# Start-up input loading: ordering of the sync queue's activation loads against the vector-parameter loads

A Trainium2 kernel in raw Bass, reviewed for correctness before it was run.

## The reference

~~~python
import math
import jax, jax.numpy as jnp
from jax import lax
import numpy as np
D_MODEL = 2048
BATCH = 1
SEQ = 256
DEPTH = 2
DEC_BATCH = 8
DEC_SEQ = 8
PAST_LEN = 2048
PAGE_SIZE = 128
N_MIXERS = 2
N_CONV_LAYERS = (DEPTH + 1) // 2
N_MLSTM_LAYERS = DEPTH // 2
CONV_WIDTH = 31
CONV_STATE = CONV_WIDTH - 1
N_HEADS = 8
DV_HEAD = D_MODEL // N_HEADS
DQK_HEAD = DV_HEAD // 2
CHUNK = 64
D_FF = -(-8 * D_MODEL // (3 * 256)) * 256
RMS_EPS = 1e-6
LN_EPS = 1e-5
kernel_name = 'hybrid_conformer_conv_mlstm_decoder_step'
def _dense(x, w):
    return jnp.einsum('btd,de->bte', x, w)
def rms_norm(x, g):
    xf = x.astype(jnp.float32)
    y = xf * lax.rsqrt(jnp.mean(xf * xf, axis=-1, keepdims=True) + RMS_EPS)
    return (y * g.astype(jnp.float32)).astype(x.dtype)
def layer_norm(x, g, b):
    xf = x.astype(jnp.float32)
    xc = xf - jnp.mean(xf, axis=-1, keepdims=True)
    var = jnp.mean(xc * xc, axis=-1, keepdims=True)
    y = xc * lax.rsqrt(var + LN_EPS) * g.astype(jnp.float32) + b.astype(jnp.float32)
    return y.astype(x.dtype)
def conv_mixer(x, past_u, w_pw1, b_pw1, w_dw, b_dw, ln_g, ln_b, w_pw2, b_pw2):
    a, g = jnp.split(_dense(x, w_pw1) + b_pw1, 2, axis=-1)
    u = a * jax.nn.sigmoid(g)
    u_full = jnp.concatenate([past_u.astype(u.dtype), u], axis=1)
    y = lax.conv_general_dilated(
        u_full, w_dw[:, None, :], window_strides=(1,), padding='VALID',
        dimension_numbers=('NWC', 'WIO', 'NWC'), feature_group_count=D_MODEL) + b_dw
    y = jax.nn.silu(layer_norm(y, ln_g, ln_b))
    out = _dense(y, w_pw2) + b_pw2
    return out, u_full[:, -CONV_STATE:]
def mlstm_cell(q, k, v, log_i, log_f, C0, n0, m0):
    B, T = q.shape[0], q.shape[1]
    L = math.gcd(T, CHUNK)
    nc = T // L
    def to_chunks(a):
        a = a.reshape((B, nc, L) + a.shape[2:])
        return jnp.swapaxes(jnp.moveaxis(a, 1, 0), 2, 3)
    causal = jnp.tril(jnp.ones((L, L), dtype=bool))
    def step(carry, inp):
        C, n, m = carry
        qb, kb, vb, ib, fb = inp
        b = jnp.cumsum(fb, axis=-1)
        a_inter = b + m[..., None]
        d_intra = b[..., :, None] - b[..., None, :] + ib[..., None, :]
        d_intra = jnp.where(causal, d_intra, -jnp.inf)
        m_t = jnp.maximum(a_inter, jnp.max(d_intra, axis=-1))
        w_inter = jnp.exp(a_inter - m_t)
        s = jnp.einsum('bhtk,bhsk->bhts', qb, kb) * jnp.exp(d_intra - m_t[..., None])
        num = (w_inter[..., None] * jnp.einsum('bhtk,bhkv->bhtv', qb, C)
               + jnp.einsum('bhts,bhsv->bhtv', s, vb))
        den = w_inter * jnp.einsum('bhtk,bhk->bht', qb, n) + jnp.sum(s, axis=-1)
        h = num / jnp.maximum(jnp.abs(den), jnp.exp(-m_t))[..., None]
        m_new = m_t[..., -1]
        g_state = jnp.exp(b[..., -1] + m - m_new)
        g_rows = jnp.exp(b[..., -1:] - b + ib - m_new[..., None])
        kw = kb * g_rows[..., None]
        C_new = g_state[..., None, None] * C + jnp.einsum('bhsk,bhsv->bhkv', kw, vb)
        n_new = g_state[..., None] * n + jnp.sum(kw, axis=2)
        return (C_new, n_new, m_new), h
    (C, n, m), hs = lax.scan(step, (C0, n0, m0), tuple(map(to_chunks, (q, k, v, log_i, log_f))))
    h = jnp.moveaxis(jnp.swapaxes(hs, 2, 3), 0, 1).reshape(B, T, N_HEADS, DV_HEAD)
    return h, C, n, m
def mlstm_mixer(x, C0, n0, m0, w_q, w_k, w_v, w_o, w_i, b_i, w_f, b_f, g_mh, w_out):
    B, T, _ = x.shape
    f32 = jnp.float32
    q = _dense(x, w_q).reshape(B, T, N_HEADS, DQK_HEAD).astype(f32) * (DQK_HEAD ** -0.5)
    k = _dense(x, w_k).reshape(B, T, N_HEADS, DQK_HEAD).astype(f32)
    v = _dense(x, w_v).reshape(B, T, N_HEADS, DV_HEAD).astype(f32)
    log_i = (_dense(x, w_i) + b_i).astype(f32)
    log_f = jax.nn.log_sigmoid((_dense(x, w_f) + b_f).astype(f32))
    o = jax.nn.sigmoid(_dense(x, w_o))
    h, C, n, m = mlstm_cell(q, k, v, log_i, log_f,
                            C0.astype(f32), n0.astype(f32), m0.astype(f32))
    h = h * lax.rsqrt(jnp.mean(h * h, axis=-1, keepdims=True) + RMS_EPS)
    h = h.reshape(B, T, D_MODEL) * g_mh.astype(f32)
    out = _dense(o * h.astype(x.dtype), w_out)
    return out, C.astype(C0.dtype), n.astype(n0.dtype), m.astype(m0.dtype)
def swiglu_ffn(x, w_gate, w_up, w_down):
    return _dense(jax.nn.silu(_dense(x, w_gate)) * _dense(x, w_up), w_down)
def setup_inputs(seed: int = 0) -> dict:
    key = jax.random.key(seed)
    ks = iter(jax.random.split(key, 40))
    def nrm(shape, scale):
        return scale * jax.random.normal(next(ks), shape, jnp.float32)
    D = D_MODEL
    NC, NM = N_CONV_LAYERS, N_MLSTM_LAYERS
    HK = N_HEADS * DQK_HEAD
    HV = N_HEADS * DV_HEAD
    return {
        'x_prompt': nrm((BATCH, SEQ, D), 1.0),
        'x_sample': nrm((DEC_BATCH, DEC_SEQ, D), 1.0),
        'cache_conv': nrm((NC, DEC_BATCH, CONV_STATE, D), 0.5),
        'state_C': nrm((NM, DEC_BATCH, N_HEADS, DQK_HEAD, DV_HEAD), 0.3),
        'state_n': nrm((NM, DEC_BATCH, N_HEADS, DQK_HEAD), 0.3),
        'state_m': nrm((NM, DEC_BATCH, N_HEADS), 0.5),
        'conv_w_pw1': nrm((NC, D, 2 * D), D ** -0.5),
        'conv_b_pw1': nrm((NC, 2 * D), 0.02),
        'conv_w_dw': nrm((NC, CONV_WIDTH, D), CONV_WIDTH ** -0.5),
        'conv_b_dw': nrm((NC, D), 0.02),
        'conv_ln_g': 1.0 + nrm((NC, D), 0.05),
        'conv_ln_b': nrm((NC, D), 0.02),
        'conv_w_pw2': nrm((NC, D, D), D ** -0.5),
        'conv_b_pw2': nrm((NC, D), 0.02),
        'mlstm_w_q': nrm((NM, D, HK), D ** -0.5),
        'mlstm_w_k': nrm((NM, D, HK), D ** -0.5),
        'mlstm_w_v': nrm((NM, D, HV), D ** -0.5),
        'mlstm_w_o': nrm((NM, D, HV), D ** -0.5),
        'mlstm_w_i': nrm((NM, D, N_HEADS), D ** -0.5),
        'mlstm_b_i': -3.0 + nrm((NM, N_HEADS), 0.1),
        'mlstm_w_f': nrm((NM, D, N_HEADS), D ** -0.5),
        'mlstm_b_f': 3.0 + nrm((NM, N_HEADS), 0.1),
        'mlstm_g_norm': 1.0 + nrm((NM, HV), 0.05),
        'mlstm_w_out': nrm((NM, HV, D), HV ** -0.5),
        'ffn_w_gate': nrm((DEPTH, D, D_FF), D ** -0.5),
        'ffn_w_up': nrm((DEPTH, D, D_FF), D ** -0.5),
        'ffn_w_down': nrm((DEPTH, D_FF, D), D_FF ** -0.5),
        'norm_mix_pre': 1.0 + nrm((DEPTH, D), 0.05),
        'norm_mix_post': 1.0 + nrm((DEPTH, D), 0.05),
        'norm_ffn_pre': 1.0 + nrm((DEPTH, D), 0.05),
        'norm_ffn_post': 1.0 + nrm((DEPTH, D), 0.05),
    }
def reference(x_prompt, x_sample, cache_conv, state_C, state_n, state_m,
              conv_w_pw1, conv_b_pw1, conv_w_dw, conv_b_dw, conv_ln_g, conv_ln_b,
              conv_w_pw2, conv_b_pw2,
              mlstm_w_q, mlstm_w_k, mlstm_w_v, mlstm_w_o, mlstm_w_i, mlstm_b_i,
              mlstm_w_f, mlstm_b_f, mlstm_g_norm, mlstm_w_out,
              ffn_w_gate, ffn_w_up, ffn_w_down,
              norm_mix_pre, norm_mix_post, norm_ffn_pre, norm_ffn_post):
    conv_zero = jnp.zeros((BATCH, CONV_STATE, D_MODEL), cache_conv.dtype)
    C_zero = jnp.zeros((BATCH, N_HEADS, DQK_HEAD, DV_HEAD), state_C.dtype)
    n_zero = jnp.zeros((BATCH, N_HEADS, DQK_HEAD), state_n.dtype)
    m_zero = jnp.zeros((BATCH, N_HEADS), state_m.dtype)
    xs = [x_prompt, x_sample]
    conv_new = [[], []]
    C_new, n_new, m_new = [[], []], [[], []], [[], []]
    for i in range(DEPTH):
        j = i // N_MIXERS
        for gi in range(2):
            x = xs[gi]
            h = rms_norm(x, norm_mix_pre[i])
            if i % N_MIXERS == 0:
                past = conv_zero if gi == 0 else cache_conv[j]
                mix, buf = conv_mixer(h, past, conv_w_pw1[j], conv_b_pw1[j], conv_w_dw[j],
                                      conv_b_dw[j], conv_ln_g[j], conv_ln_b[j],
                                      conv_w_pw2[j], conv_b_pw2[j])
                conv_new[gi].append(buf)
            else:
                if gi == 0:
                    C0, n0, m0 = C_zero, n_zero, m_zero
                else:
                    C0, n0, m0 = state_C[j], state_n[j], state_m[j]
                mix, C1, n1, m1 = mlstm_mixer(h, C0, n0, m0, mlstm_w_q[j], mlstm_w_k[j],
                                              mlstm_w_v[j], mlstm_w_o[j], mlstm_w_i[j],
                                              mlstm_b_i[j], mlstm_w_f[j], mlstm_b_f[j],
                                              mlstm_g_norm[j], mlstm_w_out[j])
                C_new[gi].append(C1)
                n_new[gi].append(n1)
                m_new[gi].append(m1)
            x = x + rms_norm(mix, norm_mix_post[i])
            f = swiglu_ffn(rms_norm(x, norm_ffn_pre[i]), ffn_w_gate[i], ffn_w_up[i], ffn_w_down[i])
            xs[gi] = x + rms_norm(f, norm_ffn_post[i])
    return (xs[0], xs[1],
            jnp.stack(conv_new[0]), jnp.stack(conv_new[1]),
            jnp.stack(C_new[0]), jnp.stack(n_new[0]), jnp.stack(m_new[0]),
            jnp.stack(C_new[1]), jnp.stack(n_new[1]), jnp.stack(m_new[1]))
_drawn_inputs = setup_inputs
def setup_inputs(seed=0):
    import zlib
    import numpy as np
    out = dict(_drawn_inputs(seed))
    spreads = {}
    factors = {}
    for name, (base, spread) in spreads.items():
        noise = np.random.default_rng([zlib.crc32(name.encode()), seed]).standard_normal(out[name].shape)
        drawn = base * np.exp(spread * noise) if base else spread * noise
        out[name] = __import__('jax').numpy.asarray(drawn.astype(out[name].dtype))
    for name, factor in factors.items():
        out[name] = (out[name] * factor).astype(out[name].dtype)
    return out
~~~

## The kernel before

This version failed with a semaphore race:

~~~text
SemaphoreRace: SP (I-135) waits for semaphore $111 vec_in >= 16, which can be met by Activation (I-2599) (incremented it to 16) and also by Activation (I-2604) (incremented it to 96): on hardware the wait may pass after either.
~~~

Parts that the change does not touch are left out, as marked.

~~~python
from contextlib import ExitStack
import concourse.bass as bass
from concourse import mybir
ALU = mybir.AluOpType
ACT = mybir.ActivationFunctionType
F32 = mybir.dt.float32
F32R = mybir.dt.float32r
P = 128
BIG = -1.0e30
AHEAD = 3
SLOTS = 4
BANKS = 4
class Phase:
    def __init__(self, name, units, groups, dmas):
        self.name, self.units, self.groups, self.dmas = name, units, groups, dmas
def plan(C, FC, H):
    segs = [24, FC - 24]
    ups = lambda l: [Phase(f"up{l}a", C // 2, segs[0] // 2, 2), Phase(f"down{l}a", segs[0] // 2, C // 4, 2),
                     Phase(f"up{l}b", C // 2, segs[1] // 2, 2), Phase(f"down{l}b", segs[1] // 2, C // 4, 2)]
    order = [Phase("pw1", C // 2, C // 2, 2), Phase("pw2", C // 2, C // 4, 2), *ups(0),
             Phase("qkv", C // 2, H, 3), Phase("o", C // 2, C // 4, 3), Phase("out", C // 2, C // 4, 2), *ups(1)]
    unit = group = landed = 0
# ... lines 23 to 41 left out
):
    _, TP, D = x_prompt.shape
    B, L, _ = x_sample.shape
    TS = B * L
    T = TP + TS
    C = D // P
    _, _, H, DK, DV = state_C.shape
    W = conv_w_dw.shape[1]
    TAIL = W - 1
    DFF = ffn_w_gate.shape[2]
    FC = DFF // P
    assert DK == P and DV == 2 * P and TP == 2 * P and TS <= 64 and C == 2 * H
    RMS_EPS, LN_EPS = 1e-6, 1e-5
    phases, n_units, segs = plan(C, FC, H)
    ph = {p.name: p for p in phases}
    UNSPLIT = ph["pw1"].units * ph["pw1"].groups
    follows = {p.name: q for p, q in zip(phases, phases[1:])}
    PREPS = ["pw1", "pw2", "up0a", "qkv", "out", "up1a", "end"]
# ... lines 60 to 65 left out
    POST_K = [3, 5, 7, 9]
    ROOTS = [0, 2, 3, 4, 6, 7, 9, 10, 12, 13]
    LN_VAR = 3
    M_STEPS = 10
    ctx = ExitStack()
    with ctx:
        def sem(name):
            return ctx.enter_context(nc.semaphore(name))
# ... lines 74 to 78 left out
            where = at[0] if place is None else place[0]
            nxt = (where + size + 31) // 32 * 32
            if place is None:
                at[0] = nxt
            else:
                place[0] = nxt
            return nc.alloc_sbuf_tensor_at(name, list(shape), dt, offset=where)
        x = sb("x", [P, C, T])
        xh = sb("xh", [P, C, T], F32R)
        xl_at = at[0]
        xl = sb("xl", [P, C, T], F32R)
        xg = sb("xg", [P, C, T], place=[at[0] - 2 * C * T * 4])
        assert at[0] % 32 == 0 and (C * T * 4) % 32 == 0
        branch_at = [at[0]]
        branch = sb("branch", [P, C, T])
        raw = sb("raw", [P, SLOTS, 2, 512])
        hi = sb("hi", [P, SLOTS, 2, 512], F32R)
        lo = sb("lo", [P, SLOTS, 2, 512], F32R)
        shared_at = at[0]
        hh = sb("hh", [P, segs[0], T], F32R)
        hl = sb("hl", [P, segs[0], T], F32R)
        shared_end = at[0]
        vrows = sb("vrows", [P, 2, P])
        n_wdw = W * C
        vcol = sb("vcol", [P, 2 * P + n_wdw])
        ident = sb("ident", [P, P])
        ones = sb("ones", [P, P])
        eps = sb("eps", [P, 2])
        rx = sb("rx", [P, T])
        rp = sb("rp", [P, T])
        root = sb("root", [P, T])
        sq = sb("sq", [P, 2, 2, T])
        acc = sb("acc", [P, T])
        accA = sb("accA", [P, T])
        accB = sb("accB", [P, T])
        tA = sb("tA", [P, 2, T])
        tB_at = at[0]
        tB = sb("tB", [P, 2, T])
        w_if = sb("w_if", [P, C, 40])
        n0_rows = sb("n0_rows", [B * H, P])
        b_gate = sb("b_gate", [H, 2])
        m0 = sb("m0", [H, B])
        mask_p = sb("mask_p", [P, TP])
        mask_s = sb("mask_s", [TS, TS])
        seg = sb("seg", [TS, B])
        assert at[0] <= nc.sbuf_usable_end, at[0]
        here = [shared_at]
        u_smp = sb("u_smp", [P, C, B, TAIL + L], place=here)
        u_rows_at = here[0]
        cache_rows = sb("cache_rows", [B // 2 * TAIL, 2, D], place=here)
        u_rows = sb("u_rows", [TS, 2, D], place=[u_rows_at])
        u_prm_at = here[0]
        u_prm = sb("u_prm", [P, C, TAIL + TP], place=here)
        x_rows2 = sb("x_rows2", [TS, D], place=[u_prm_at])
        assert here[0] <= shared_end
        x_rows = sb("x_rows", [P, 2, D], place=[branch_at[0]])
        wdw_rows = sb("wdw_rows", [P, 4, P], place=here)
        u_new = sb("u_new", [P, C, TS], place=here)
        assert here[0] <= shared_end
        spare = [xl_at]
        pair = lambda name, *shape: sb(name, [P, *shape], place=spare)
        u_pair = pair("u_pair", 2, B, TAIL + L)
        w_pair = pair("w_pair", W, 2)
        b_pair = pair("b_pair", 2)
        prod = pair("prod", 2, 2, TS)
        y_pair = pair("y_pair", 2, TS)
        assert here[0] <= shared_end
        here = [shared_at]
        cell = lambda name, shape: sb(name, shape, place=here)
        hn = cell("hn", [P, C, T])
        qT = cell("qT", [P, T])
        kT = cell("kT", [P, T])
        vT = cell("vT", [P, 2, T])
        v_tok = cell("v_tok", [P, 3, DV])
        kw = cell("kw", [P, 3, DK])
        kw_seq = cell("kw_seq", [TS, B, DK])
        prob = cell("prob", [P, 3 * P])
        prob_s = cell("prob_s", [TS, TS])
        rows = cell("rows", [H, 2 * T + TS])
        rows_h = cell("rows_h", [H, 2 * T + TS])
        C0 = cell("C0", [P, B, DV])
        qw_seq = cell("qw_seq", [P, B, TS])
        inter = cell("inter", [TS, DV])
        qn = cell("qn", [P, TS])
        g_state = cell("g_state", [P, B])
        hq = cell("hq", [P, 2, T])
        Cn_prm = cell("Cn_prm", [P, DV + B + 1])
        c_tok = cell("c_tok", [P, 3, H])
        gr_tok = cell("gr_tok", [P, 3, H])
        tC = cell("tC", [P, 2, T])
        n0T = cell("n0T", [P, B * H])
        n_new = cell("n_new", [P, B * H + H])
        assert here[0] <= shared_end, (here[0], shared_end)
        here = [shared_at]
        row = lambda name, n=T: sb(name, [H, n], place=here)
        i_row, f_row, f_abs, f_min, b_row, c_row, keep_row, cut_row, gr_row, cum_row = (
            row(n) for n in ("i_row", "f_row", "f_abs", "f_min", "b_row", "c_row",
                             "keep_row", "cut_row", "gr_row", "cum_row"))
        m_row = sb("m_row", [H, T], place=[tB_at])
        assert here[0] <= shared_at + C * T * 4
        here = [shared_at]
        y_rows = sb("y_rows", [P, 3, D], place=here)
        PS = ctx.enter_context(nc.psum_tensor("PS", [P, 8, 512], F32))
        v_at = {}
        vec_dmas = []
        for k, (name, ap) in enumerate((("mix_pre", norm_mix_pre), ("mix_post", norm_mix_post),
                                        ("ffn_pre", norm_ffn_pre), ("ffn_post", norm_ffn_post))):
            for l in range(2):
                v_at[f"{name}{l}"] = 2 * C * k + C * l
            vec_dmas.append((2 * C * k, 2 * C, 0, ap.rearrange("l (c p) -> (l c) p", p=P)))
        r0 = 0
        for name, ap, n in (("b_pw1", conv_b_pw1, 2 * C), ("b_dw", conv_b_dw, C), ("ln_g", conv_ln_g, C),
                            ("ln_b", conv_ln_b, C), ("b_pw2", conv_b_pw2, C), ("g_mh", mlstm_g_norm, C)):
            v_at[name] = P + r0
            vec_dmas.append((r0, n, 1, ap.rearrange("l (c p) -> (l c) p", p=P)))
            r0 += n
        vec_rows = [P, r0]
        v_at["w_dw"] = 2 * P
        def vec(name, c, n=1):
            return vcol[:, bass.ds(c + v_at[name], n)]
        raw_in = [sem(f"raw_in{s}") for s in range(SLOTS)]
        hi_done, lo_done, units_used = sem("hi_done"), sem("lo_done"), sem("units_used")
        bank_done = sem("bank_done")
        banks_read = sem("banks_read")
        x_in = [sem("x_in0"), sem("x_in1")]
        vec_in, wdw_in, cache_in, gates_in, C0_in = (sem(n) for n in ("vec_in", "wdw_in", "cache_in", "gates_in", "C0_in"))
        consts_ready, vec_turned, vec_ready = sem("consts_ready"), sem("vec_turned"), sem("vec_ready")
        x_turned, cache_turned, cache_ready = sem("x_turned"), sem("cache_turned"), sem("cache_ready")
        prep_scaled, pair_scaled, prep_front, prep_act = sem("prep_scaled"), sem("pair_scaled"), sem("prep_front"), sem("prep_act")
        prep_sq, prep_hi, prep_lo, prep_sum = sem("prep_sq"), sem("prep_hi"), sem("prep_lo"), sem("prep_sum")
        stat_sum, stat_root, stat_inv, ln_step = sem("stat_sum"), sem("stat_root"), sem("stat_inv"), sem("ln_step")
        sums_clear = sem("sums_clear")
        br_out, br_sq, br_acc = sem("br_out"), sem("br_sq"), sem("br_acc")
        up_gate, up_silu, up_prod, up_hi, h_ready = (sem(n) for n in ("up_gate", "up_silu", "up_prod", "up_hi", "h_ready"))
        glu_in, glu_sig, glu_out, conv_step, conv_sq, conv_sum, smp_step, smp_out = (
            sem(n) for n in ("glu_in", "glu_sig", "glu_out", "conv_step", "conv_sq", "conv_sum", "smp_step", "smp_out"))
        u_packed, u_turned, u_copied, u_out = sem("u_packed"), sem("u_turned"), sem("u_copied"), sem("u_out")
        gate_mm, row_dve, row_act, row_turned, row_cols, n0_turned = (
            sem(n) for n in ("gate_mm", "row_dve", "row_act", "row_turned", "row_cols", "n0_turned"))
        masks_ready, w_if_ready = sem("masks_ready"), sem("w_if_ready")
        head_rows, tables, scores, kv_turned = sem("head_rows"), sem("tables"), sem("scores"), sem("kv_turned")
        decay_in, decay_exp, qw_ready, qn_ready = sem("decay_in"), sem("decay_exp"), sem("qw_ready"), sem("qn_ready")
        kw_ready, kw_seq_ready, v_ready, prob_ready = sem("kw_ready"), sem("kw_seq_ready"), sem("v_ready"), sem("prob_ready")
        den_done, den_abs, den_max, den_inv, num_done = (sem(n) for n in ("den_done", "den_abs", "den_max", "den_inv", "num_done"))
        inter_done, inter_ready = sem("inter_done"), sem("inter_ready")
        hq_ready, hq_sq, hq_sum, hq_ln, hq_rs, hn_ready = (
            sem(n) for n in ("hq_ready", "hq_sq", "hq_sum", "hq_ln", "hq_rs", "hn_ready"))
        Cp_done, Cp_read, Cs_done, C_new, n_scaled, n_done = (
            sem(n) for n in ("Cp_done", "Cp_read", "Cs_done", "C_new", "n_scaled", "n_done"))
        o_gate = sem("o_gate")
        C_out, Cp_out, m_out, n_turned, n_copied, y_turned, y_copied, y_out, stored = (
            sem(n) for n in ("C_out", "Cp_out", "m_out", "n_turned", "n_copied", "y_turned", "y_copied", "y_out", "stored"))
        def landed(phase, k, s):
            return phase.landed0 + 16 * phase.dmas * (k + 1)
        def bank_of(group):
            return (group % 2) * BANKS
        def wait_bank(eng, p, g, m):
            if m < BANKS - 1:
                eng.wait_ge(bank_done, g * 3 + (3 * p.group0 + m + 1))
            else:
                eng.wait_ge(units_used, g * p.units + (p.unit0 + p.units))
        def acc_count(p, g, m):
            return g * BANKS + (sq_no[p.name] * (C + 1) + 1 + m)
        def out_count(p, g):
            return g * 3 + sq_no[p.name] * 3 * (C // BANKS)
        def weight_dmas(p, g, j, slot):
            pair = lambda ap: ap.rearrange("(k p) n -> p k n", p=P)
            rows2 = lambda w, first: pair(w)[:, first:first + 2, :]
            half = BANKS // 2 * P
            if p.name == "pw1":
                w = rows2(conv_w_pw1[0], 2 * j)
                yield raw[:, slot, :, 0:half], w[:, :, bass.ds(g * half, half)]
                yield raw[:, slot, :, half:2 * half], w[:, :, bass.ds(g * half + D, half)]
            elif p.name[:2] == "up":
                l, s0 = int(p.name[2]), seg_of[p.name[3]] * P
                yield raw[:, slot, :, 0:half], rows2(ffn_w_gate[l], 2 * j)[:, :, bass.ds(g * half + s0, half)]
                yield raw[:, slot, :, half:2 * half], rows2(ffn_w_up[l], 2 * j)[:, :, bass.ds(g * half + s0, half)]
            elif p.name == "qkv":
                yield raw[:, slot, :, 0:P], rows2(mlstm_w_q[0], 2 * j)[:, :, bass.ds(g * P, P)]
                yield raw[:, slot, :, P:2 * P], rows2(mlstm_w_k[0], 2 * j)[:, :, bass.ds(g * P, P)]
                yield raw[:, slot, :, 2 * P:4 * P], rows2(mlstm_w_v[0], 2 * j)[:, :, bass.ds(g * DV, DV)]
            else:
                w, first = {"pw2": (conv_w_pw2[0], 0), "o": (mlstm_w_o[0], 0), "out": (mlstm_w_out[0], 0)}.get(
                    p.name) or (ffn_w_down[int(p.name[4])], seg_of[p.name[5]])
                w = rows2(w, first + 2 * j)[:, :, bass.ds(g * 512, 512)]
                yield raw[:, slot, 0, :], w[:, 0, :]
                if p.dmas == 2:
                    yield raw[:, slot, 1, :], w[:, 1, :]
                else:
                    yield raw[:, slot, 1, 0:256], w[:, 1, 0:256]
                    yield raw[:, slot, 1, 256:512], w[:, 1, 256:512]
        block = ctx.enter_context(nc.Block())
        @block.sync
        def _(sp):
            for k in range(2):
                cols = slice(k * D // 2, (k + 1) * D // 2)
                for t in range(2):
                    sp.dma_start(x_rows[:, t, cols], x_prompt[0, t * P:(t + 1) * P, cols]).then_inc(x_in[k], 16)
                sp.dma_start(x_rows2[:, cols], x_sample.rearrange("b t d -> (b t) d")[:, cols]).then_inc(x_in[k], 16)
                if k == 0:
                    sp.wait_ge(vec_in, 16)
            def load(p, g, j, k_in_phase, n):
                slot = j % SLOTS if p.units % SLOTS == 0 else k_in_phase % SLOTS
                if p is ph["pw1"] or isinstance(n, int) and n < UNSPLIT + SLOTS:
                    if not isinstance(n, int) or n >= SLOTS:
                        sp.wait_ge(units_used, n - (SLOTS - 1))
                else:
                    sp.wait_ge(lo_done, n - (SLOTS - 1 + UNSPLIT))
                for dst, src in weight_dmas(p, g, j, slot):
                    sp.dma_start(dst, src).then_inc(raw_in[slot], 16)
            for p in phases:
                per = 1 if p.units % SLOTS == 0 else 2
                first = 0
                if p.name in ("pw1", "pw2"):
                    for j in range(p.units):
                        load(p, 0, j, j, p.unit0 + j)
                    first = 1
                with sp.Fori(first, p.groups // per) as it:
                    for r in range(per):
                        for j in range(p.units):
                            load(p, it * per + r, j, r * p.units + j, it * (per * p.units) + (p.unit0 + r * p.units + j))
            for k in range(C // 4):
                cols = slice(512 * k, 512 * (k + 1))
                sp.wait_ge(y_copied, 3 * (k + 1))
                for t in range(2):
                    sp.dma_start(y_prompt[0, t * P:(t + 1) * P, cols], y_rows[:, t, cols]).then_inc(y_out, 16)
                sp.dma_start(y_sample.rearrange("b t d -> (b t) d")[:, cols], y_rows[0:TS, 2, cols]).then_inc(y_out, 16)
            sp.wait_ge(y_out, 16 * 3 * (C // 4))
        @block.gpsimd
        def _(pool):
            g = nc.gpsimd
            g.memset(ident[:, :], 0.0).then_inc(consts_ready, 1)
            pool.wait_ge(consts_ready, 1)
            g.affine_select(out=ident[:, :], in_=ident[:, :], compare_op=ALU.not_equal, fill=1.0, base=0,
                            pattern=[[-1, P]], channel_multiplier=1).then_inc(consts_ready, 1)
            g.memset(ones[:, :], 1.0).then_inc(consts_ready, 1)
            g.memset(eps[:, 0:1], RMS_EPS).then_inc(consts_ready, 1)
            g.memset(eps[:, 1:2], LN_EPS).then_inc(consts_ready, 1)
            pool.dma_start(cache_rows[:, :, :], cache_conv[0].rearrange("(r b) t d -> (b t) r d", r=2)).then_inc(cache_in, 16)
            pool.dma_start(conv_sample[0, :, 0:TAIL - L, :], cache_conv[0, :, L:TAIL, :]).then_inc(stored, 16)
            def clear_sums(k, *sums):
                for s in sums:
                    last = g.memset(s[:, :], 0.0)
                last.then_inc(sums_clear, 1)
                pool.wait_ge(sums_clear, k)
            def scale_pair(name, j):
                two = slice(2 * j, 2 * j + 2)
                g.tensor_tensor(branch[:, two, :], branch[:, two, :],
                                rp[:, :].rearrange("p (a t) -> p a t", a=1).broadcast_to([P, 2, T]),
                                ALU.mult).then_inc(pair_scaled, 1)
            def sum_prep(name, k_clear):
                q0 = C // 2 * sq_preps.index(name)
                if k_clear > 2:
                    pool.wait_ge(prep_sum, 2 * q0)
                    pool.wait_ge(stat_root, ROOTS[2 * k_clear - 2])
                clear_sums(k_clear, accA)
                if name in posts:
                    pool.wait_ge(stat_inv, POST_K[posts.index(name)])
                    scale_pair(name, 1)
                for j in range(C // 2):
                    if name in posts and j + 2 < C // 2:
                        scale_pair(name, j + 2)
                    pool.wait_ge(prep_sq, q0 + j + 1)
                    for i in range(2):
                        k = 2 * (q0 + j) + i
                        if i or j:
                            pool.wait_ge(prep_sum, k)
                        g.tensor_tensor(accA[:, :], accA[:, :], sq[:, j % 2, i, :], ALU.add).then_inc(prep_sum, 1)
            sum_prep("pw1", 1)
            g.memset(w_if[:, :, :], 0.0).then_inc(w_if_ready, 1)
            pool.wait_ge(w_if_ready, 1)
            with nc.allow_non_contiguous_dma(reason="gate weights and states of a few bytes a row"):
                pool.dma_start(w_if[:, :, 0:H], mlstm_w_i[0].rearrange("(c p) h -> p c h", p=P)).then_inc(gates_in, 16)
                pool.dma_start(w_if[:, :, 32:32 + H], mlstm_w_f[0].rearrange("(c p) h -> p c h", p=P)).then_inc(gates_in, 16)
                pool.dma_start(b_gate[:, 0:1], mlstm_b_i.rearrange("l h -> h l")).then_inc(gates_in, 16)
                pool.dma_start(b_gate[:, 1:2], mlstm_b_f.rearrange("l h -> h l")).then_inc(gates_in, 16)
                pool.dma_start(m0[:, :], state_m[0].rearrange("b h -> h b")).then_inc(gates_in, 16)
            pool.dma_start(n0_rows[:, :], state_n[0].rearrange("b h k -> (b h) k")).then_inc(gates_in, 16)
            g.memset(mask_p[:, :], 0.0)
            g.memset(mask_s[:, :], 0.0)
            g.memset(seg[:, :], 1.0).then_inc(masks_ready, 1)
            pool.wait_ge(masks_ready, 1)
            g.affine_select(out=mask_p[:, :], in_=mask_p[:, :], compare_op=ALU.is_ge, fill=BIG, base=0,
                            pattern=[[1, TP]], channel_multiplier=-1)
            g.affine_select(out=mask_s[:, :], in_=mask_s[:, :], compare_op=ALU.is_ge, fill=BIG, base=0,
                            pattern=[[1, TS]], channel_multiplier=-1)
            g.affine_select(out=seg[:, :], in_=seg[:, :], compare_op=ALU.is_ge, fill=0.0, base=0,
                            pattern=[[-L, B]], channel_multiplier=1).then_inc(masks_ready, 1)
            pool.wait_ge(masks_ready, 2)
            g.affine_select(out=mask_s[:, :], in_=mask_s[:, :], compare_op=ALU.is_ge, fill=BIG, base=0,
                            pattern=[[-L, B], [0, L]], channel_multiplier=1)
            last = g.affine_select(out=seg[:, :], in_=seg[:, :], compare_op=ALU.is_ge, fill=0.0, base=L - 1,
                                   pattern=[[L, B]], channel_multiplier=-1)
            last.then_inc(masks_ready, 1)
            pool.wait_ge(stat_root, 2)
            g.memset(accA[:, :], 0.0).then_inc(conv_sum, 1)
            g.memset(accB[:, :], 0.0).then_inc(conv_sum, 1)
            pool.wait_ge(vec_ready, 2)
            steps = 1 + 2 * W
            def step(ins):
                ins.then_inc(smp_step, 1)
            with pool.Fori(0, C // 2) as q:
                two = bass.ds(q * 2, 2)
                pool.wait_ge(banks_read, q + 1)
                g.tensor_copy(u_pair[:, :, :, :], u_smp[:, two, :, :])
                taps = vcol[:, 2 * P:2 * P + n_wdw].rearrange("p (j c) -> p j c", c=C)
                g.tensor_copy(w_pair[:, :, :], taps[:, :, two])
                step(g.tensor_copy(b_pair[:, :], vcol[:, bass.ds(q * 2 + v_at["b_dw"], 2)]))
                by_seq = lambda ap: ap.rearrange("p c (b t) -> p c b t", b=B)
                wide_ = lambda ap, n: ap.rearrange("p (c a b) -> p c a b", a=1, b=1).broadcast_to([P, 2, n, TS // n])
                for j in range(W + 1):
                    if j < W:
                        pool.wait_ge(smp_step, q * steps + (2 * j if j > 1 else 1))
                        step(g.tensor_tensor(by_seq(prod[:, j % 2, :, :]), u_pair[:, :, :, j:j + L],
                                             wide_(w_pair[:, j, :], B), ALU.mult))
                    if j > 0:
                        done = 2 * j if j < W else 2 * W
                        pool.wait_ge(smp_step, q * steps + done)
                        step(g.tensor_tensor(by_seq(y_pair[:, :, :]), by_seq(prod[:, (j - 1) % 2, :, :]),
                                             wide_(b_pair[:, :], B) if j == 1 else by_seq(y_pair[:, :, :]), ALU.add))
                pool.wait_ge(smp_step, q * steps + (2 * W + 1))
                g.tensor_copy(branch[:, two, TP:T], y_pair[:, :, :]).then_inc(smp_out, 1)
                pool.wait_ge(smp_out, q + 1)
                for i in range(2):
                    c = q * 2 + i
                    pool.wait_ge(conv_sq, q * 2 + (i + 1))
                    pool.wait_ge(conv_sum, q * 4 + (2 * i + 2))
                    g.tensor_tensor(accA[:, :], accA[:, :], branch[:, c, :], ALU.add).then_inc(conv_sum, 1)
                    g.tensor_tensor(accB[:, :], accB[:, :], sq[:, 0, i, :], ALU.add).then_inc(conv_sum, 1)
            pool.wait_ge(u_copied, 2 * C // 4)
            for b in range(B):
                pool.dma_start(conv_sample[0, b, TAIL - L:TAIL, :], u_rows[b * L:(b + 1) * L, 0, :]).then_inc(u_out, 16)
            pool.dma_start(conv_prompt[0, 0, :, :], u_rows[0:TAIL, 1, :]).then_inc(u_out, 16)
            pool.wait_ge(ln_step, 1)
            sum_prep("up0a", 2)
            sum_prep("qkv", 3)
            pool.dma_start(C0[:, :, :], state_C[0, :, 0, :, :].rearrange("b k v -> k b v")).then_inc(C0_in, 16)
            g.memset(qw_seq[:, :, :], 0.0)
            g.memset(keep_row[:, :], 1.0)
            g.memset(cut_row[:, :], 0.0).then_inc(masks_ready, 1)
            pool.wait_ge(masks_ready, 4)
            g.memset(keep_row[:, 0:1], 0.0)
            g.memset(keep_row[:, TP:T:L], 0.0)
            g.memset(cut_row[:, 0:1], BIG)
            g.memset(cut_row[:, TP:T:L], BIG).then_inc(masks_ready, 1)
            pool.wait_ge(row_dve, M_STEPS)
            with nc.allow_non_contiguous_dma(reason="64 stabilisers"):
                pool.dma_start(m_prompt.rearrange("l b h -> h (l b)"), m_row[:, TP - 1:TP]).then_inc(m_out, 16)
                pool.dma_start(m_sample[0].rearrange("b h -> h b"), m_row[:, TP + L - 1:T:L]).then_inc(m_out, 16)
            def states(h, last):
                pool.wait_ge(C_new, h * B + B)
                pool.wait_ge(Cp_read, h + 1)
                pool.dma_start(C_prompt[0, 0, bass.ds(h, 1), :, :].rearrange("h k v -> k (h v)"), Cn_prm[:, 0:DV]).then_inc(Cp_out, 16)
                pool.dma_start(C_sample[0, :, bass.ds(h, 1), :, :].rearrange("b h k v -> k (b h) v"), C0[:, :, :]).then_inc(C_out, 16)
                pool.wait_ge(Cp_out, h * 16 + 16)
                pool.wait_ge(C_out, h * 16 + 16)
                if not last:
                    pool.dma_start(C0[:, :, :], state_C[0, :, bass.ds(h + 1, 1), :, :].rearrange("b h k v -> k (b h) v")).then_inc(C0_in, 16)
            with pool.Fori(0, H - 1) as h:
                states(h, False)
            states(H - 1, True)
            sum_prep("up1a", 4)
            pool.wait_ge(n_copied, 1)
            pool.dma_start(n_sample[0].rearrange("b h k -> (b h) k"), vrows[0:B * H, 0, :]).then_inc(stored, 16)
            pool.dma_start(n_prompt[0].rearrange("b h k -> (b h) k"), vrows[B * H:B * H + H, 0, :]).then_inc(stored, 16)
            pool.wait_ge(stat_inv, POST_K[-1])
            for j in range(1, C // 2):
                scale_pair("end", j)
            pool.wait_ge(Cp_out, 16 * H)
            pool.wait_ge(C_out, 16 * H)
            pool.wait_ge(m_out, 32)
            pool.wait_ge(u_out, 16 * (B + 1))
            pool.wait_ge(stored, 16 * 3)
        def window(p, w, split, before):
            fixed = isinstance(w, int)
            for j in range(p.units):
                for f in before.get(j, []):
                    f()
                k = j + AHEAD
                if p is ph["pw1"] and not (fixed and w * p.units + k >= UNSPLIT):
                    continue
                if fixed:
                    u = w * p.units + k
                    q, r = p, u
                    if u >= p.units * p.groups:
                        if p.name not in follows:
                            continue
                        q, r = follows[p.name], u - p.units * p.groups
                    split(q, r // SLOTS, (q.unit0 + r) % SLOTS, q.unit0 + r)
                else:
                    split(p, w * (p.units // SLOTS) + k // SLOTS, k % SLOTS, w * p.units + (p.unit0 + k))
            for f in before.get(p.units, []):
                f()
        @block.scalar
        def _(act):
            s = nc.scalar
            def split(p, quad, slot, n):
                act.wait_ge(raw_in[slot], landed(p, quad, slot))
                if not isinstance(n, int) or n >= UNSPLIT + SLOTS:
                    act.wait_ge(units_used, n - (SLOTS - 1))
                s.activation(hi[:, slot, :, :], raw[:, slot, :, :], ACT.Copy).then_inc(hi_done, 1)
# ... lines 480 to 550 left out
            def stat_rx(k, group):
                b = BANKS * (group % 2)
                cut = 512 - T
                stat(k, (PS[:, b, T:512], root[:, 0:cut]), (PS[:, b + 1, T:2 * T - cut], root[:, cut:T]))
            for r, n, k, src in vec_dmas:
                act.dma_start(vrows[r:r + n, k, :], src).then_inc(vec_in, 16)
            wdw = conv_w_dw[0].rearrange("j (c p) -> (j c) p", p=P)
            for k in range(4):
# ... lines 559 to 686 left out
        def _(dve):
# ... lines 688 to 810 left out
            def preps(name, first=(), then=()):
                n = C // 2
                out = {j: [lambda j=j: prep_back_part(name, j)] if name != "pw1" else [] for j in range(n)}
                if name != "pw1":
                    for j in range(n):
                        out[max(0, j - 1)].insert(0 if j == 0 else len(out[j - 1]), lambda j=j: prep_front_part(name, j))
                out[0] = list(first) + out[0]
                out[n] = out.get(n, []) + list(then)
# ... lines 819 to 1038 left out
        def _(pe):
# ... lines 1040 to 1103 left out
            pe.wait_ge(consts_ready, 5)
            pe.wait_ge(vec_in, 16 * len(vec_dmas))
            for k in range(2):
                ins = turn(PS[:, 0, k * P:k * P + vec_rows[k]], vrows[0:vec_rows[k], k, :], ident[0:vec_rows[k], 0:vec_rows[k]])
# ... lines 1108 to 1288 left out
_INS = ["x_prompt", "x_sample", "cache_conv", "state_C", "state_n", "state_m", "conv_w_pw1", "conv_b_pw1",
# ... lines 1290 to 1293 left out
def kernel(**inputs):
# ... lines 1295 to 1307 left out
    for name in _INS:
        a = np.ascontiguousarray(inputs[name])
        arrays[f"in_{name}"] = a
        args.append(nc.dram_tensor(f"in_{name}", a.shape, mybir.dt.from_np(a.dtype), kind="ExternalInput").ap())
    for name, shape in outs:
        args.append(nc.dram_tensor(f"out_{name}", shape, F32, kind="ExternalOutput").ap())
# ... lines 1314 to 1317 left out
~~~

## The change

The kernel loads `x` in two column halves from the sync queue, while the scalar queue loads the norm gains, biases and other vectors into `vrows`. The sync queue pauses after the first half of `x`, so that the small vector loads are not held up behind the second half and the weight stream on the shared DMA engines. The change states that pause as the completion of the whole batch of vector loads, the same count the tensor engine uses before it transposes them.

~~~diff
--- before.py
+++ after.py
@@ -275,9 +275,9 @@
                 for t in range(2):
                     sp.dma_start(x_rows[:, t, cols], x_prompt[0, t * P:(t + 1) * P, cols]).then_inc(x_in[k], 16)
                 sp.dma_start(x_rows2[:, cols], x_sample.rearrange("b t d -> (b t) d")[:, cols]).then_inc(x_in[k], 16)
                 if k == 0:
-                    sp.wait_ge(vec_in, 16)
+                    sp.wait_ge(vec_in, 16 * len(vec_dmas))
             def load(p, g, j, k_in_phase, n):
                 slot = j % SLOTS if p.units % SLOTS == 0 else k_in_phase % SLOTS
                 if p is ph["pw1"] or isinstance(n, int) and n < UNSPLIT + SLOTS:
                     if not isinstance(n, int) or n >= SLOTS:
~~~

## The check

The check is the build for the chip, then a run in the instruction-level simulator with its race detector on. The run must end, and the outputs must be finite and agree with the reference within bounds. The ways it can end:

A. it passes
B. a data race: two accesses to the same memory (SBUF, PSUM or DRAM) that nothing orders, a PSUM bank conflict among them
C. a semaphore race: a wait that different increments can meet, or an increment or clear that is not ordered with a wait and can change what the wait sees
D. deadlock or hang: instructions wait on each other for ever, whether the build finds the cycle, the simulator stops, or the run times out
E. NaN or inf turns up in an output or on the way
F. wrong values: finite, but they differ from the reference by more than the check allows
G. a read of memory that was never written or still holds another tile's data, or an access out of bounds
H. the build refuses the kernel: no space, an operand or instruction that the hardware rules do not allow, or a check of the builder such as low-precision accumulation
I. the chip stops the program with an error

## The review, before the run

**The changed wait.** The only incrementer of `vec_in` in the code shown is `act.dma_start(vrows[r:r + n, k, :], src).then_inc(vec_in, 16)`, once per entry of `vec_dmas`. That list gets four norm entries (pre and post, mixer and FFN) and six others (`b_pw1`, `b_dw`, `ln_g`, `ln_b`, `b_pw2`, `g_mh`). This makes ten DMAs and a final value of 160.

The old threshold of 16 could be reached by whichever of the ten landed first, or by a mixture of partial increments. The Trainium skill's DMA page says that a DMA's engines finish independently, and that DMAs in flight on one semaphore can fill each other's count.

At 160 no proper subset suffices, since any nine give at most 144 and partial engine counts cannot replace a missing one. The wait therefore has one meaning: all ten have landed. `pe.wait_ge(vec_in, 16 * len(vec_dmas))` already uses this threshold.

**Deadlock.** SP now stops until ACT's ten DMAs finish. In the visible scalar block those DMAs come directly after the helper definitions, with no wait in front of them. They read external inputs and write `vrows`, which has its own allocation.

The old report numbers the increment to 16 as I-2599 and the increment to 96 as I-2604. That is one DMA per instruction number, consistent with an uninterrupted run. Nothing SP issues after the pause (second half of `x`, weights) is needed for these loads. Lines 480 to 550 are hidden; a wait there on `x_in[1]` or `raw_in` outside a helper would be the only way to a cycle. The helpers' structure makes that unlikely.

**`x_in`.** Each half has two prompt DMAs and one sample DMA, so each semaphore ends at 48. The halves use separate semaphores, so the second cannot satisfy a wait for the first. The extra delay only makes half 1 land later.

**Placement of the early buffers.** `x_rows` takes 16384 bytes of the 20480 in `branch`. `x_rows2` (8192) lies inside `u_prm` (18304). The first shared layout adds up to 19456 + 16384 + 18304 + 2048 + 4096 = 60288 bytes, against 61440 for `hh` and `hl`. `cache_rows` and `wdw_rows` do not overlap `x_rows2`.

**Vector rows.** The norm loads fill rows 0 to 127 of half 0. The others fill 32 + 5·16 = 112 rows of half 1, matching `vec_rows = [P, r0]`. PE transposes only those rows, after the full count. The later stores of `n` from `vrows` are behind `n_copied`.

**Weight ring.** `load` uses slots 0 to 3 freely at the start. It then waits for `units_used >= n - 3`, or for `lo_done >= n - 67` once units are split (`UNSPLIT` is 64). A later start of the stream does not change these counts.

**Other full-count waits.** `y_out` gets 12 DMAs against 192, `u_out` 9 against 144, `stored` 3 against 48, and `m_out` 2 against 32. `Cp_out` and `C_out` are waited for head by head, with one DMA in flight on each.

**Numerics.** No arithmetic, layout or dtype changes. A pause on a DMA queue cannot change values unless an unordered reader or writer of the same bytes exists.

**Least trust.** The earlier report concerned a wait at the very start of SP's program, so the rest of that run says little. The hidden bodies for ACT, DVE and PE could hold another race, for example in the reuse of `x_rows2` as `u_prm` or of `xh` as `xg`. No visible line supports such a fault, and the one reported wait is fully repaired.

Chances: A 0.81, B 0.05, C 0.06, D 0.02, E 0.01, F 0.03, G 0.01, H 0.005, I 0.005.

Forecast: A

## The result

The version passed the check.

## Why

**The changed wait.** SP now stops at `sp.wait_ge(vec_in, 16 * len(vec_dmas))`. The list gets four norm entries, from the loop over `mix_pre`, `mix_post`, `ffn_pre` and `ffn_post`. It gets six more from the loop over `b_pw1` to `g_mh`. The threshold is therefore 160.

The only increment of `vec_in` in the printed code is on ACT: `act.dma_start(vrows[r:r + n, k, :], src).then_inc(vec_in, 16)`, once per entry. Ten entries add 160 in all. Any nine give at most 144, so the wait can pass only when all ten are complete.

**What the earlier run decides.** The two versions differ in this threshold alone. With 16, the detector reported that the wait could be met by I-2599, which brought the semaphore to 16, and by I-2604, which brought it to 96. With 160 the check passes.

The two reported numbers lie five instructions apart and the two values five increments apart, as one vector DMA per instruction would give. Ten transfers can be in flight at once on one semaphore, so a value of 16 did not say which of them had landed.

**What the pause protects.** Nothing SP issues after the wait touches `vrows`. The wait only delays the second half of `x` and the weight stream. The data dependency on `vrows` belongs to PE, which waits for the full count in both versions: `pe.wait_ge(vec_in, 16 * len(vec_dmas))`. The reported fault was an ambiguous wait, not a named read of bytes that had not landed.

**Why the longer wait does not hang.** ACT's ten DMAs read external inputs and write `vrows`. In the printed lines, the loop follows the helper `stat_rx` with no wait in front of it. The start of the scalar block is partly left out, but the run ended, so no cycle exists there.

**Neighbouring semaphores.** The two halves of `x` use `x_in[0]` and `x_in[1]`, with three DMAs and 48 each. Increments of the later half cannot fill the count of the earlier one. The `raw_in` thresholds count weight DMAs, and the `units_used` and `lo_done` thresholds count units of work; none of them depends on when the stream starts.

**Slips that would break it (not run).**
- `16 * (len(vec_dmas) - 1)` is 144. Nine whole transfers, or a mixture of partial ones from all ten, could meet it, so the wait would be ambiguous again.
- `16 * (len(vec_dmas) + 1)` is 176. No printed increment could ever reach it, and SP would stop before the weight loads.
- Suppose ACT's vector loop were put behind a wait on `x_in[1]`. In code order SP's wait on `vec_in` precedes its DMAs for the second half, and ACT's wait would precede the vector DMAs. SP would wait for ACT and ACT for SP.

**What the evidence does not settle.** The report names the sixth increment as the second candidate; why that one and not another is not shown. A version with the pause removed was not run. The two runs carry no timings, so the cost of the longer pause is unknown. The bodies left out were checked only by the passing run.

## On a chip

The Trainium skill's page "DMA: Bandwidth & Descriptors" says that the engines of a DMA finish independently and that only the full count means all data landed, so the 160 threshold should hold on a chip whatever the landing order. How long SP is held there, and what that costs the weight stream, is open; nothing shown measures it.

## The review in hindsight

The forecast was right. The deciding step was "any nine give at most 144 and partial engine counts cannot replace a missing one": it counts every printed increment of `vec_in` and shows that only the final value meets the wait. It also used the spacing of the instruction numbers in the old report, and the same threshold already present on PE, as cross-checks.

The deadlock question was put in the right place. The review named a hidden wait on `x_in[1]` or `raw_in` ahead of ACT's vector loop as the only way to a cycle, and gave a hang 0.02. "Only" was too strong: a hidden wait on any semaphore whose increments follow from the second half of `x` or the weights would close the same cycle.

It could have stated more directly that SP's wait guards no data, since no later SP instruction touches `vrows`. It came close with "Nothing SP issues after the pause (second half of `x`, weights) is needed for these loads", which settles the hang but not the purpose of the wait. This is a minor gap and does not affect the result.

## What to carry to other kernels

When several DMAs with no wait between them are in flight on one semaphore, wait for the total of all of them, or give each its own semaphore; a smaller threshold can be met by different increments. The detector reported such a wait here although it only paced a queue and guarded no data. When a threshold is raised to the full total, count the increments to see that it can be reached, and check that none of them depends on something the waiting engine issues later.
